# A change to a kernel

A Trainium2 kernel in raw Bass. Each change is traced through the code before it is run; then its result is given, and at the end why.

## The inputs

From the reference program:

~~~python
D_MODEL = 1024
BATCH = 1
SEQ = 128
DEPTH = 2
DEC_BATCH = 1
DEC_SEQ = 512
PAST_LEN = 128
GRID_W = 64
EPS = 1e-6
ROPE_THETA = 10000.0
QBLOCK = 128
NEG_INF = -1e30
NA_HEADS = 6
NA_DH = 64
NA_WIN_R = 8
NA_WIN_C = 16
NA_QB = NA_WIN_C
NA_KB = 2 * NA_WIN_C
NA_WIDTH = NA_HEADS * NA_DH
POOL_WINDOWS = (2, 4, 8, 16)
POOL_G = 64
POOL_WIDTH = POOL_G * len(POOL_WINDOWS)
MLA_HEADS = 6
MLA_NOPE = 64
MLA_ROPE = 32
MLA_QK = MLA_NOPE + MLA_ROPE
MLA_V = 64
MLA_Q_RANK = 256
MLA_KV_RANK = 128
MLA_WIDTH = MLA_HEADS * MLA_V
MIX_WIDTH = NA_WIDTH + POOL_WIDTH + MLA_WIDTH
IN_SPLITS = (NA_WIDTH, NA_WIDTH, NA_WIDTH, POOL_WIDTH, MLA_Q_RANK, MLA_KV_RANK, MLA_ROPE)
IN_WIDTH = sum(IN_SPLITS)
PEER_HEADS = 8
PEER_NKEYS = 128
PEER_NEXP = PEER_NKEYS * PEER_NKEYS
PEER_DKEY = 128
PEER_TOPK = 16
PEER_TOK_BLOCK = 128
kernel_name = 'hybrid_flow_backbone_step'
~~~

The reference program's inputs, by name, type and shape:

~~~text
x_prompt: float32 [1, 128, 1024]
x_sample: float32 [1, 512, 1024]
c: float32 [1, 1024]
cache_nat_k: float32 [1, 2, 128, 6, 64]
cache_nat_v: float32 [1, 2, 128, 6, 64]
cache_mla_ckv: float32 [1, 2, 128, 128]
cache_mla_krope: float32 [1, 2, 128, 32]
c_ctx: float32 [1024]
w_mod: float32 [2, 1024, 6144]
b_mod: float32 [2, 6144]
norm1: float32 [2, 1024]
norm2: float32 [2, 1024]
w_in: float32 [2, 1024, 1824]
na_q_norm: float32 [2, 64]
na_k_norm: float32 [2, 64]
na_rel_bias: float32 [2, 6, 15, 31]
pool_w: float32 [2, 4, 64, 64]
pool_scale: float32 [2, 256]
mla_cq_norm: float32 [2, 256]
mla_ckv_norm: float32 [2, 128]
mla_w_uq: float32 [2, 256, 6, 96]
mla_w_ukv: float32 [2, 128, 6, 128]
mla_q_norm: float32 [2, 96]
mla_k_norm: float32 [2, 96]
w_out: float32 [2, 1024, 1024]
peer_wq: float32 [2, 1024, 1024]
peer_subkeys: float32 [2, 2, 128, 64]
peer_u: float32 [2, 16384, 1024]
peer_v: float32 [2, 16384, 1024]
~~~

## The kernel

This version passes the check below. Parts that the changes do not touch are left out, as marked.

~~~python
import numpy as np
import concourse.bass as bass
from concourse import mybir
from contextlib import ExitStack
P = 128
D = 1024
KC = D // P
LAYERS = 2
NB = 5
CTX = NB
NKB = NB + 1
GRID_W, ROWS, STRIP = 64, 8, 16
EPS = 1e-6
HEADS = 6
DH = 64
# ... lines 16 to 21 left out
PH, NKEYS, TOPK = 8, 128, 16
# ... lines 23 to 27 left out
V_BMOD, V_N1, V_N2, V_CQ, V_CTX, V_C, V_END = 0, 48, 56, 64, 66, 74, 82
G_NQ, G_NK, G_MQ, G_MK, G_CKV, G_POOL, G_END = 0, 64, 128, 224, 320, 448, 704
CHUNK = {f"m{i}": ("mod", 512 * i, 512) for i in range(12)}
CHUNK.update(A=("in", 0, WIDTH), B=("in", WIDTH, WIDTH), C=("in", 2 * WIDTH, WIDTH),
             D=("in", 3 * WIDTH, POOL_W + QR), E=("in", 3 * WIDTH + POOL_W + QR, KVR + ROPE),
# ... lines 33 to 40 left out
U_RING, V_RING, DIAGS = 4, 4, 7
V_LAG, DIAG_LAG = 20, 18
# ... lines 43 to 63 left out
class Steps:
    def __init__(self, sem, steps):
        self.sem, self.no = sem, {step: i + 1 for i, step in enumerate(steps)}
    def at(self, step):
        return self.no[step]
    def done(self, step):
        return self.sem, self.no[step]
class Slots:
# ... lines 72 to 79 left out
    def fills(self, key):
        return self.full[self.slot(key)]
    def filled(self, key):
        return self.fills(key), self.no[key] // self.n + 1
class Banks:
    def __init__(self, full, free):
        self.full, self.free, self.n = full, free, len(full)
        self.at, self.turn, self.prior = {}, {}, {}
# ... lines 88 to 96 left out
        self.at[key], self.turn[key] = best, self.count[lead]
# ... lines 98 to 104 left out
    def fills(self, key):
        return self.full[self.lead(key)]
    def frees(self, key):
        return self.free[self.lead(key)]
    def filled(self, key):
        return self.full[self.lead(key)], self.turn[key]
# ... lines 111 to 197 left out
def tail(l, t):
# ... lines 199 to 201 left out
    for i in range(n + 1):
        if i < n:
            out += [("o", l, blocks[i], 0), ("o", l, blocks[i], 1)]
        if i:
            out += [("nT", "n2", l, blocks[i - 1])]
        if i < n:
            out += [("nx", "n2", l, blocks[i])]
# ... lines 209 to 220 left out
def row_steps(first, end):
    out = []
    for r in range(first, end):
        out += [("row", r)]
        past = r - V_LAG - 2
        if past >= 0 and past % BLOCK_ROWS == BLOCK_ROWS - 1:
            out += [("fin", past // BLOCK_ROWS), ("st", past // BLOCK_ROWS)]
    return out
def weave(first, end, mixer):
    total = sum(cost(s) for s in mixer)
    out, i, done, n = [], 0, 0.0, end - first
    for step in row_steps(first, end):
        out += [step]
        if step[0] != "row" or step[1] % TOPK == TOPK - 1:
# ... lines 235 to 248 left out
            + attention(l, items_of("na", TAILS[2])) + tail(l, 2))
def sample_back(l):
    return attention(l, items_of("na", TAILS[3])) + tail(l, 3)
def first_units(queries):
    return queries[:1] + [("top", 0)] + queries[1:2] + [("top", 1)] + queries[2:3] + [("score", 2)] + queries[3:]
# ... lines 254 to 271 stand in the diff
    plan += weave(858, 980, sample_back(1))
    plan += row_steps(980, ALL_ROWS + V_LAG + 2)
    return plan
def fills_of(step):
    kind = step[0]
    if kind == "vec":
        return [(("vec", step[1]), 1, step), (("subk", step[1]), 1, step)]
    if kind == "mrow":
        return [(("r", step[1], step[2]), 1, step)]
    if kind == "mcol" and step[2] in (0, 6):
        return [(("mc", step[1], "n1" if step[2] == 0 else "n2"), 1, ("mcol", step[1], step[2] + 3))]
    if kind == "nT":
        return [((*step[1:], hf), 1, step) for hf in range(2)]
    if kind == "pr":
# ... lines 286 to 298 left out
    if kind == "pp":
# ... lines 300 to 319 left out
    if kind == "fin":
        l, b = divmod(step[1], NB)
        return [(("g", 1, l, b, j), 1, step) for j in range(2)]
    if kind == "row" and step[1] % TOPK == TOPK - 1 and step[1] // TOPK + 3 < UNITS:
        return [(("score", step[1] // TOPK + 3), 1, ("row", step[1] + 1))]
    if kind == "top":
        return [(("score", step[1]), 1, step)]
    if kind == "score":
        return [(step, 1, ("row", 0))]
    return []
def build(nc, x_prompt, x_sample, c, c_ctx, cache_nat_k, cache_nat_v, cache_mla_ckv, cache_mla_krope,
# ... lines 331 to 335 left out
    with ExitStack() as ctx:
# ... lines 337 to 339 left out
        def sem(name):
            if name not in sems:
                sems[name] = ctx.enter_context(nc.semaphore(name))
            return sems[name]
        def family(name, n):
            return [sem(f"{name}{i}") for i in range(n)]
# ... lines 346 to 348 left out
        ML = sb("mla_qkv_or_x_and_queries", 8832)
        RI = sb("expert_rows", (U_RING + V_RING) * D)
        PQ = sb("first_queries", PH * P)
        WR = sb("weight_ring", SLOTS * KC * 512)
        SC = sb("scratch", 3776)
# ... lines 354 to 357 left out
        gate_rows = sb("gate_rows", 2 * D, parts=2)
        rows = [sb(f"vec_rows{l}", P) for l in range(LAYERS)]
# ... lines 360 to 367 left out
        ident = sb("ident", P)
# ... lines 369 to 371 left out
        AB = sb("mod_cols", 4 * 16)
# ... lines 373 to 388 left out
        def xb(b):
            if b < 2:
                return HO[:, 0:D] if b else XP[:, :]
            at = (0, 3840, 4864)[b - 2]
# ... lines 393 to 396 left out
        def pq_of(b):
            lo = (1024, 5888, 6912)[max(b - 2, 0)]
            at = PQ[:, :] if b < 2 else ML[:, lo:lo + D]
# ... lines 400 to 438 left out
        mod_row = SC[0:2, 2560:3072]
# ... lines 440 to 458 left out
        plan = whole_order()
# ... lines 460 to 463 left out
        banks = Banks(family("bank_full", 4), family("bank_free", 4))
# ... lines 465 to 467 left out
        def bank(key):
            return work[:, banks.lead(key), :]
# ... lines 470 to 475 left out
        for step in plan:
            kind = step[0]
            if kind == "nx" or kind == "pr" and step[1] != "C":
# ... lines 479 to 481 left out
            if kind == "pr" and step[1] != "C" or kind in ("up", "kv"):
# ... lines 483 to 487 left out
        stats = Slots(family("sums_ready", 4), stat_turns)
        qn_at, qn_prior, in_slot, side = {}, {}, [None] * 3, 0
        for key in qn_turns:
# ... lines 491 to 499 left out
        n2_turns = [s[1:] for s in of_kind("nx") if s[1] == "n2"]
        def prior(turns, key, n=1):
            i = turns.index(key)
            return turns[i - n] if i >= n else None
        def squares_ahead(step):
            made = {("uq", *s[1:]) if s[0] == "up" else ("ukv", *s[1:]) if s[0] == "kv" else s[1:]: i
                    for s, i in when.items() if s[0] in ("pr", "up", "kv")}
# ... lines 507 to 523 left out
        for step in plan:
# ... lines 525 to 527 left out
            if ch:
                chunk_end[ch] = step
        chunk_no = {ch: i for i, ch in enumerate(chunks)}
        next_chunk = {chunk_end[ch]: i + SLOTS for i, ch in enumerate(chunks) if i + SLOTS < len(chunks)}
        ends = [when[chunk_end[ch]] for ch in chunks]
        assert all(ends[i] < ends[i + 1] for i in range(len(ends) - 1))
# ... lines 534 to 539 stand in the diff
        k_out, v_out, latent_out, y_out = (sem(n) for n in ("k_out", "v_out", "latent_out", "y_out"))
        x_stored = family("x_stored", 4)
        setup = sem("setup")
        ROWS_CLEARED, IDENT_CLEARED, IDENTITY, SKT_CLEARED, IOTA_I, SET_UP = 2, 3, 5, 7, 8, 9
        silu_done, vec_cols = sem("silu_done"), sem("vec_cols")
        mod_ready = Steps(sem("mod_cols_ready"), [s for s in of_kind("mcol") if s[2] in (3, 9)])
# ... lines 546 to 548 left out
        tokens_scaled = Steps(sem("tokens_scaled"), [s[1:] for s in of_kind("nx")])
        keys_scaled = Steps(sem("keys_scaled"), of_kind("ks"))
        gained = Steps(sem("gain_applied"), [k for s in plan for k in (
            [s[1:]] if s[0] == "sc" and s[1] != "D" else [("uq", *s[1:])] if s[0] == "us" else
            [("ukv", *s[1:])] if s[0] == "ks" else [])])
        roped = Steps(sem("roped"), [("uq" if s[0] == "us" else "ukv", *s[1:]) for s in of_kind("us", "ks")
                                     if 1 <= s[2] < NB])
        rope_step = sem("rope_step")
        pool_in_ready = Steps(sem("pool_in_ready"), [s[2:] if s[0] == "pr" else s[1:] for s in of_kind("pr", "pp")
                                                             if s[0] == "pp" or s[1] == "D" and not pooled_later(*s[2:])])
        rope_keys = Steps(sem("rope_keys_copied"), [s[2:] for s in of_kind("pr") if s[1] == "E"])
# ... lines 560 to 567 left out
        x_updated = Steps(sem("x_updated"), of_kind("o", "fin"))
        sum_gated = sem("peer_sum_gated")
        u_in, v_in = family("u_row_in", U_RING), family("v_row_in", V_RING)
# ... lines 571 to 575 left out
        def position(key):
            unit = key[1]
            return when[("row", (unit - 3) * TOPK + TOPK - 1)] if unit > 2 else -1
        def chunk_in(ch):
            return weights_in[chunk_no[ch] % SLOTS], 16 * (chunk_no[ch] // SLOTS + 1)
        def multiplied(step):
            if step[0] == "mrow":
                return banks.filled(("r", *step[1:]))
            if step[0] == "pr":
# ... lines 585 to 599 left out
        def _(sp):
# ... lines 601 to 612 left out
            def first_weights():
                for no in range(SLOTS):
                    weights(no)
            def load_vectors(l):
                if l == 0:
                    sp.wait_ge(setup, ROWS_CLEARED)
                for a, n, src in ((V_BMOD, 48, b_mod[l]), (V_N1, KC, norm1[l]), (V_N2, KC, norm2[l]),
                                  (V_CQ, 2, mla_cq_norm[l]), (V_CTX, KC, c_ctx), (V_C, KC, c)):
                    sp.dma_start(rows[l][a:a + n, :], src.rearrange("(j p) -> j p", p=P)).then_inc(vectors_in, 16)
# ... lines 622 to 625 left out
            def load_prompt():
                sp.dma_start(XP[:, :], x_prompt).then_inc(xp_in, 16)
            def load_gains(l):
                if l:
                    sp.wait_ge(mask_added.sem, mask_added.at([k for k in biased_items if k[0] == l - 1][-1]))
                    sp.wait_ge(*banks.filled(("pv", l - 1, "na", NB - 1)))
                for a, n, src in ((G_NQ, DH, na_q_norm), (G_NK, DH, na_k_norm), (G_MQ, QK, mla_q_norm),
                                  (G_MK, QK, mla_k_norm), (G_CKV, KVR, mla_ckv_norm), (G_POOL, POOL_W, pool_scale)):
                    sp.dma_start(gains[:, a:a + n], src[l].partition_broadcast(P)).then_inc(gains_in, 16)
                sp.dma_start(w_uq, mla_w_uq[l].rearrange("(k p) n -> p k n", p=P)).then_inc(small_in, 16)
                sp.dma_start(w_ukv, mla_w_ukv[l]).then_inc(small_in, 16)
# ... lines 637 to 642 stand in the diff
            def load_cached(l):
                if l:
                    sp.wait_ge(*banks.filled(("pv", l - 1, "na", NB - 1)))
                sp.dma_start(ckc[:, :], cache_nat_k[l]).then_inc(cached_in, 16)
                sp.dma_start(ckvc[:, :], cache_mla_ckv[l]).then_inc(cached_in, 16)
# ... lines 648 to 654 left out
            def load_x(l, b):
                if b == 1:
                    sp.wait_ge(tokens_ready, NB * l + 1)
# ... lines 658 to 661 left out
                if b == 2:
                    sp.wait_ge(*banks.filled(("pv", l, "mla", NB - 1)))
# ... lines 664 to 666 left out
            def load_bias(l):
                sp.wait_ge(*banks.filled(("ukv", l, CTX)))
                sp.wait_ge(*roped.done(("ukv", l, NB - 1)))
# ... lines 670 to 688 left out
            def store_block(n):
                l, b = divmod(n, NB)
                if l == 0 and b == 0:
                    return
                sp.wait_ge(*x_updated.done(("fin", n)))
                if l == 0:
                    sp.dma_start(x_mid[(b - 1) * P:b * P, :], HO[:, b * D:(b + 1) * D]).then_inc(x_stored[b - 1], 16)
# ... lines 696 to 702 stand in the diff
                if step[0] in does:
                    does[step[0]](*step[1:])
                if step in next_chunk:
                    weights(next_chunk[step])
            sp.wait_ge(y_out, 16 * NB)
# ... lines 708 to 713 left out
        def _(pool):
            g = nc.gpsimd
            for l in range(LAYERS):
                g.memset(rows[l][:, :], 0.0).then_inc(setup, 1)
            g.memset(ident[:, :], 0.0).then_inc(setup, 1)
            g.memset(half[:, :], -0.5).then_inc(setup, 1)
            pool.wait_ge(setup, IDENT_CLEARED)
            g.affine_select(out=ident[:, :], in_=ident[:, :], compare_op=ALU.not_equal, fill=1.0,
# ... lines 722 to 727 left out
            def rstd(key, n, mul, add):
# ... lines 729 to 731 left out
                g.tensor_scalar(stat_cols(stp, key, n), stat_cols(stat, key, n), mul, add,
                                ALU.mult, ALU.add).then_inc(stat_biased, 1)
                pool.wait_ge(stat_biased, rstd_ready.at(key))
                g.tensor_tensor(stat_cols(rst, key, n), stat_cols(stp, key, n), half[:, 0:n],
                                ALU.pow).then_inc(rstd_ready.sem, 1)
            def norm(k, l, b):
                rstd((k, l, b), 1, 1.0 / D, EPS)
            def project(ch, l, b):
                if ch != "C":
                    n, mul, add = {"A": (HEADS, 1.0, DH * EPS), "B": (HEADS, 1.0 / DH, EPS),
                                   "D": (1, 1.0 / QR, EPS), "E": (1, 1.0 / KVR, EPS)}[ch]
                    rstd((ch, l, b), n, mul, add)
# ... lines 744 to 747 left out
            def rope(key):
                if not 1 <= key[2] < NB:
                    return
                b, done = key[2], roped.at(key)
# ... lines 752 to 766 left out
                g.tensor_tensor(v, v, turned, ALU.add).then_inc(roped.sem, 1)
# ... lines 768 to 772 left out
            def gather(table, ring, row_in, row_done, row):
                n = len(ring)
                if row >= n:
                    pool.wait_ge(row_done, row - n + 1)
                col = row // TOPK % 4 * TOPK + row % TOPK
                g.indirect_dma_start(ring[row % n], None, table,
                                     bass.IndirectOffsetOnAxis(ap=idx_st[:, col:col + 1], axis=0),
                                     ).then_inc(row_in[row % n], 16)
            def row_u(row):
                if row % TOPK == 0:
                    pool.wait_ge(idx_ready, row // TOPK + 1)
                gather(peer_u, u_ring, u_in, u_done, row)
            def expert_row(r):
                if r == 0:
                    for row in range(U_RING):
                        row_u(row)
# ... lines 789 to 793 left out
            does = {"nx": norm, "pr": project, "up": queries_up, "kv": keys_up, "us": rope_queries,
                    "ks": rope_keys_of, "row": expert_row}
            for step in plan:
                if step[0] in does:
                    does[step[0]](*step[1:])
        @block.scalar
        def _(sc):
            a_ = nc.scalar
            def vectors(l):
                if l == 0:
                    sc.wait_ge(vec_cols, 1)
                    a_.activation(sct[:, :], cols[:, V_CTX:V_END], ACT.Silu).then_inc(silu_done, 1)
# ... lines 806 to 808 left out
            def norm(k, l, b):
                key = (k, l, b)
                stat_free(key)
                if k == "n2":
                    sc.wait_ge(*x_updated.done(("o", l, b, 1)))
# ... lines 814 to 818 left out
                elif b == 0:
                    if l:
                        sc.wait_ge(*x_updated.done(("fin", 0)))
                        sc.wait_ge(*x_updated.done(("fin", 1)))
# ... lines 823 to 825 left out
                else:
                    if l:
                        sc.wait_ge(*x_updated.done(("fin", b)))
# ... lines 829 to 832 left out
                    elif l:
                        sc.wait_ge(*banks.filled(("n2", 0, NB - 1, 1)))
                    if l and b > 2:
                        sc.wait_ge(*banks.filled(("o", l, 0, 1)))
                        sc.wait_ge(*banks.filled(("n2", l, 0, 1)))
                    src, junk = HO[:, b * D:(b + 1) * D], xn1(l, b)
# ... lines 839 to 851 stand in the diff
                if k == "n1" and l and b:
                    sc.wait_ge(x_stored[b - 1], 16)
                sc.wait_ge(*mod_ready.done(("mcol", l, 3 if k == "n1" else 9)))
                sc.wait_ge(*banks.filled(key))
                for j in range(4):
                    kk = 4 + j
                    ga, sh = a0 + 2 * kk + cnd, a0 + 16 + 2 * kk + cnd
                    ins = a_.activation(hT(b, kk), bank(key)[:, j * P:(j + 1) * P], ACT.Identity,
                                        bias=AB[:, sh:sh + 1], scale=AB[:, ga:ga + 1])
                ins.then_inc(banks.frees(key), 1)
# ... lines 862 to 864 left out
            def project(ch, l, b):
                key = (ch, l, b)
                if ch == "C":
                    sc.wait_ge(*banks.filled(key))
                    a_.activation(v_na(b), bank(key)[:, 0:WIDTH], ACT.Copy).then_inc(banks.frees(key), 1)
                    return
                squares_free(key)
                if ch in "AB":
                    sc.wait_ge(*banks.filled(key))
                    a_.activation(sq[:, 0:WIDTH], bank(key)[:, 0:WIDTH], ACT.Square).then_inc(squares.sem, 1)
# ... lines 875 to 878 left out
                a_.activation(sq[:, 0:n], bank(key)[:, lo:lo + n], ACT.Square,
                              accum_out=stat_cols(stat, key, 1)).then_inc(stats.fills(key), 1)
            def turn(ch, l, b):
# ... lines 882 to 884 left out
                a_.activation(dst, bank(key)[:, 0:3 * P].rearrange("p (j t) -> p j t", j=3),
                              ACT.Copy).then_inc(banks.frees(key), 1)
            def cached_turn(l):
# ... lines 888 to 890 left out
                a_.activation(kn_tile(CTX)[:, 0], bank(key)[:, 0:3 * P].rearrange("p (j t) -> p j t", j=3),
                              ACT.Copy).then_inc(banks.frees(key), 1)
# ... lines 893 to 895 left out
            def latent_queries(l, b):
# ... lines 897 to 899 left out
                for j in range(2):
                    ins = a_.activation(lat_T[:, j, :], bank(key)[:, j * P:(j + 1) * P], ACT.Copy,
                                        scale=cols[:, V_CQ + j:V_CQ + j + 1])
                ins.then_inc(banks.frees(key), 1)
            def queries_up(l, b):
# ... lines 905 to 907 left out
                a_.activation(sq.rearrange("p (a n) -> p a n", a=2), pair(key)[:, :, 0:288],
                              ACT.Square).then_inc(squares.sem, 1)
            def heads_evac(name, l, b, tile):
                for part, (h0, h1) in enumerate(((0, 4), (4, 6))):
                    key = (name, l, b, part)
                    sc.wait_ge(*banks.filled(key))
                    a_.activation(tile[:, h0:h1, :],
                                  bank(key)[0:QK, 0:(h1 - h0) * P].rearrange("p (h t) -> p h t", h=h1 - h0),
                                  ACT.Copy).then_inc(banks.frees(key), 1)
            def queries_turn(l, b):
                if l and b in (1, 3):
                    sc.wait_ge(*x_updated.done(("fin", b + 1)))
# ... lines 920 to 922 left out
            def latent_keys(l, b):
# ... lines 924 to 926 left out
                a_.activation(lat_T[:, 0, :], bank(key)[:, 0:P], ACT.Copy).then_inc(banks.frees(key), 1)
# ... lines 928 to 934 left out
            def key_squares(l, b):
# ... lines 936 to 938 left out
                a_.activation(sq, qn(key), ACT.Square).then_inc(squares.sem, 1)
            def pooled(l, grp, g):
# ... lines 941 to 943 left out
                elif grp:
                    sc.wait_ge(*banks.filled(("kmt", l, CTX, 1)))
                    sc.wait_ge(*roped.done(("ukv", l, NB - 1)))
# ... lines 947 to 949 left out
                if grp:
                    a_.activation(d_T[1], pair(key)[0:POOL_G, :, :], ACT.Copy).then_inc(banks.frees(key), 1)
                else:
                    a_.activation(d_T[0], bank(key)[0:POOL_G, 0:2 * P].rearrange("p (g t) -> p g t", g=2),
                                  ACT.Copy).then_inc(banks.frees(key), 1)
            def exponentials(l, kind, b, h):
# ... lines 956 to 963 left out
                at = HEADS * rss.slot(rkey) + h
                src = bank(key) if n <= 512 else wide(key)
                a_.activation(prob[i % 2][:, 0:n], src[:, 0:n], ACT.Exp, bias=nmax[:, i % 2:i % 2 + 1],
                              accum_out=rsum[:, at:at + 1]).then_inc(banks.frees(key), 1)
            def turn_probs(l, kind, b, h):
                item = (l, kind, b, h)
                i = item_no[item]
                for part, (lo, hi) in enumerate(turn_parts(kind, b)):
                    if not turned_by_dve(item, part):
# ... lines 973 to 976 left out
                        a_.activation(prob_T[i % 2][:, lo:hi, :],
                                      bank(key)[:, 0:(hi - lo) * P].rearrange("p (k q) -> p k q", q=P),
                                      ACT.Copy).then_inc(banks.frees(key), 1)
            def mixed_turn(l, b):
                if prior(ot_turns, (l, b)):
                    sc.wait_ge(*banks.filled(("o", *prior(ot_turns, (l, b)), 1)))
                for part in range(2):
                    key = ("ot", l, b, part)
                    sc.wait_ge(*banks.filled(key))
                    a_.activation(o_T[:, 4 * part:4 * part + 4, :], bank(key).rearrange("p (k t) -> p k t", k=4),
                                  ACT.Copy).then_inc(banks.frees(key), 1)
            def queries_evac(l, t, h):
                key, n = ("q", l, t, h), len(TAILS[t])
                sc.wait_ge(*banks.filled(key))
                if n == 1:
# ... lines 992 to 996 left out
                    a_.activation(dst, bank(key)[:, 0:P], ACT.Copy).then_inc(banks.frees(key), 1)
                else:
# ... lines 999 to 1001 left out
                    a_.activation(dst, bank(key)[:, 0:n * P].rearrange("p (b t) -> p b t", b=n),
                                  ACT.Copy).then_inc(banks.frees(key), 1)
# ... lines 1004 to 1012 left out
            def diagonal(row):
# ... lines 1014 to 1016 left out
                if row >= DIAGS:
                    sc.wait_ge(v_done, row - DIAGS + 1)
                col, at = unit % 2 * TOPK + k, row % DIAGS
                a_.activation(diags[:, at * P:(at + 1) * P], ident[:, :], ACT.Copy,
                              scale=wgt[:, col:col + 1]).then_inc(diag_ready, 1)
            def expert_row(r):
# ... lines 1023 to 1030 left out
                if past >= 0 and past % BLOCK_ROWS == BLOCK_ROWS - 1:
                    n = past // BLOCK_ROWS
                    if n:
                        sc.wait_ge(*x_updated.done(("fin", n - 1)))
                    sc.wait_ge(v_done, past + 1)
                    a_.activation(block_sum[:, :], acc[:, :], ACT.Copy).then_inc(sum_copied, 1)
            does = {"vec": vectors, "nx": norm, "nT": norm_evac, "mrow": mod_row_evac, "pr": project, "tu": turn,
# ... lines 1038 to 1040 left out
                    "row": expert_row}
            for step in plan:
                if step[0] in does:
                    does[step[0]](*step[1:])
        @block.vector
        def _(dve):
# ... lines 1047 to 1049 left out
            def vectors(l):
                if l == 0:
                    dve.wait_ge(setup, SET_UP)
                key = ("vec", l)
                dve.wait_ge(*banks.filled(key))
                v_.tensor_copy(cols[:, :], bank(key)[:, 0:P]).then_inc(banks.frees(key), 1)
# ... lines 1056 to 1061 left out
                v_.tensor_copy(skT[l][64:P, NKEYS:], bank(key)[64:P, 0:P]).then_inc(banks.frees(key), 1)
            def mod_cols(l, m):
# ... lines 1064 to 1067 left out
                a0, jsh, g0 = (0, 0, V_N1) if k == "n1" else (32, 3 * KC, V_N2)
                dve.wait_ge(*banks.freed(("vec", l)))
                dve.wait_ge(*banks.filled(key))
                ps = bank(key)
                def col(j):
                    return cols[:, j:j + KC].unsqueeze(2).broadcast_to([P, KC, 2])
                def two(ap):
                    return ap.rearrange("p (j c) -> p j c", c=2)
                v_.tensor_tensor(two(AB[:, a0 + 16:a0 + 32]), two(ps[:, 0:16]), col(V_BMOD + jsh), ALU.add)
                v_.tensor_tensor(two(abt[:, :]), two(ps[:, 16:32]), col(V_BMOD + jsh + KC),
                                 ALU.add).then_inc(banks.frees(key), 1)
# ... lines 1079 to 1084 stand in the diff
                if k == "n2":
                    dst, src = xn2, xb(b)
                elif b == 0:
                    dst, src = xn1(l, 0), xb(0)
                else:
                    dst, src = xn1(l, b), HO[:, b * D:(b + 1) * D]
                v_.tensor_scalar(dst, src, stat_cols(rst, key, 1), None, ALU.mult).then_inc(tokens_scaled.sem, 1)
            def norm_evac(k, l, b):
# ... lines 1093 to 1096 left out
                dve.wait_ge(*mod_ready.done(("mcol", l, 3 if k == "n1" else 9)))
                dve.wait_ge(*banks.filled(key))
                for kk in range(4):
                    ga, sh = a0 + 2 * kk + cnd, a0 + 16 + 2 * kk + cnd
                    ins = v_.tensor_scalar(hT(b, kk), bank(key)[:, kk * P:(kk + 1) * P],
                                           AB[:, ga:ga + 1], AB[:, sh:sh + 1], ALU.mult, ALU.add)
                ins.then_inc(banks.frees(key), 1)
            def head_sums(key, view):
# ... lines 1105 to 1107 left out
                v_.tensor_reduce(stat_cols(stat, key, HEADS), view, AX.X, ALU.add).then_inc(stats.fills(key), 1)
# ... lines 1109 to 1116 left out
            def per_head(key, dst, src, h0, n):
                r = stat_cols(rst, key, 8)[:, h0:h0 + n]
                return v_.tensor_tensor(dst, src, r.unsqueeze(2).broadcast_to(list(src.shape)), ALU.mult)
            def gain_mul(key, view, g0, n):
                g = gains[:, g0:g0 + n]
                if len(view.shape) == 3:
                    g = g.unsqueeze(1).broadcast_to(list(view.shape))
                dve.wait_ge(gains_in, 96 * (key[1] + 1))
                v_.tensor_tensor(view, view, g, ALU.mult).then_inc(gained.sem, 1)
            def project(ch, l, b):
# ... lines 1127 to 1138 left out
            def pool_part(l, b):
                key = ("pp", l, b)
                dve.wait_ge(*banks.filled(key))
                v_.tensor_copy(pool_in[:, b - 1, :], bank(key)[:, 0:POOL_W]).then_inc(banks.frees(key), 1)
                dve.wait_ge(*banks.freed(key))
                dve.sem_inc(pool_in_ready.sem, 1)
            def scale(ch, l, b):
# ... lines 1146 to 1148 left out
                if ch in "AB":
                    rows_ = heads(qn(key)[:, 0:WIDTH])
                    per_head(key, rows_, heads(bank(key)[:, 0:WIDTH]), 0, HEADS).then_inc(banks.frees(key), 1)
# ... lines 1152 to 1155 left out
                v_.tensor_scalar(qn(key)[:, 0:n], bank(key)[:, lo:lo + n], stat_cols(rst, key, 1),
                                 None, ALU.mult).then_inc(banks.frees(key), 1)
# ... lines 1158 to 1162 left out
            def scale_queries(l, b):
# ... lines 1164 to 1170 left out
                ins.then_inc(banks.frees(key), 1)
                dve.wait_ge(*banks.freed(key))
                gain_mul(key, q, G_MQ, QK)
            def assemble(l, b):
# ... lines 1175 to 1181 left out
                ins.then_inc(banks.frees(key), 1)
# ... lines 1183 to 1197 left out
            def pooled(l, g, b):
# ... lines 1199 to 1201 left out
                v_.tensor_tensor(HO[:, b * D + a0:b * D + a0 + 2 * POOL_G], bank(key)[:, 0:2 * POOL_G],
                                 gains[:, G_POOL + 2 * POOL_G * g:G_POOL + 2 * POOL_G * (g + 1)],
                                 ALU.mult).then_inc(banks.frees(key), 1)
            def score_maxima(l, kind, b, h):
# ... lines 1206 to 1210 left out
                if kind == "na" and b > 0:
# ... lines 1212 to 1219 left out
                    v_.tensor_tensor(loc, loc, bv, ALU.add).then_inc(bias_added.sem, 1)
# ... lines 1221 to 1223 left out
                    v_.tensor_tensor(loc, loc, mv.broadcast_to([P, m, ROWS, STRIP]),
                                     ALU.add).then_inc(mask_added.sem, 1)
# ... lines 1226 to 1230 left out
            def turn_probs(l, kind, b, h):
                item = (l, kind, b, h)
                i = item_no[item]
                for part, (lo, hi) in enumerate(turn_parts(kind, b)):
                    if turned_by_dve(item, part):
# ... lines 1236 to 1239 left out
                        v_.tensor_copy(prob_T[i % 2][:, lo:hi, :],
                                       bank(key)[:, 0:(hi - lo) * P].rearrange("p (k q) -> p k q", q=P)
                                       ).then_inc(banks.frees(key), 1)
            def head_values(l, kind, b, h):
# ... lines 1244 to 1246 left out
                at = HEADS * rss.slot(rkey)
                dve.wait_ge(*banks.filled(key))
                v_.reciprocal(rinv[:, :], rsum[:, at:at + HEADS]).then_inc(inv_ready.sem, 1)
                dve.wait_ge(*inv_ready.done(rkey))
                a0 = b * D + (0 if kind == "na" else WIDTH + POOL_W)
                v_.tensor_tensor(heads(HO[:, a0:a0 + WIDTH]), heads(bank(key)[:, 0:WIDTH]),
                                 rinv[:, :].unsqueeze(2).broadcast_to([P, HEADS, DH]),
                                 ALU.mult).then_inc(banks.frees(key), 1)
            def mixer_out(l, b, j):
# ... lines 1256 to 1260 left out
                if prior(of_o, step):
                    dve.wait_ge(*x_updated.done(prior(of_o, step)))
                dve.wait_ge(*banks.filled(gkey))
                dve.wait_ge(*banks.filled(step))
                v_.tensor_copy(gated, bank(gkey)).then_inc(banks.frees(gkey), 1)
                dve.wait_ge(*banks.freed(gkey))
                v_.tensor_tensor(gated, bank(step), gated, ALU.mult).then_inc(banks.frees(step), 1)
                xs = xb(b)[:, j * 512:(j + 1) * 512]
                dve.wait_ge(*banks.freed(step))
                v_.tensor_tensor(xs, xs, gated, ALU.add).then_inc(x_updated.sem, 1)
            of_o = of_kind("o")
            TOP_STEPS = 14
            def topk(unit):
# ... lines 1274 to 1282 left out
                v_.tensor_copy(tk["scores"], bank(key)[:, 0:2 * NKEYS]).then_inc(banks.frees(key), 1)
# ... lines 1284 to 1341 left out
                nums = tk["sif"].rearrange("p (s a) -> p s a", s=2).unsqueeze(2).broadcast_to([P, 2, 16, 16])
# ... lines 1343 to 1345 left out
                step(v_.tensor_reduce(tk["pick"], hot3, AX.X, ALU.add))
                yield
                after_step()
                step(v_.scalar_tensor_tensor(out=tk["flat"], in0=tk["pick"][:, 0:16], scalar=float(NKEYS),
                                             in1=tk["pick"][:, 16:32], op0=ALU.mult, op1=ALU.add))
# ... lines 1351 to 1354 left out
                v_.tensor_scalar(idx_st[:, of_unit(unit)], tk["flat"], float(layer * NEXP), None,
                                 ALU.add).then_inc(idx_ready, 1)
# ... lines 1357 to 1370 left out
            def finish(n):
                l, b = divmod(n, NB)
                dve.wait_ge(sum_copied, n + 1)
                for j in range(2):
                    key, part = ("g", 1, l, b, j), block_sum[:, j * 512:(j + 1) * 512]
                    dve.wait_ge(*banks.filled(key))
                    v_.tensor_tensor(part, part, bank(key), ALU.mult).then_inc(banks.frees(key), 1)
# ... lines 1378 to 1380 left out
                v_.tensor_tensor(out, xb(b), block_sum[:, :], ALU.add).then_inc(x_updated.sem, 1)
            ahead = [iter(())]
            def expert_row(r):
# ... lines 1384 to 1388 left out
                if r < ALL_ROWS:
                    if r % BLOCK_ROWS == 0:
                        dve.wait_ge(tokens_ready, r // BLOCK_ROWS + 1)
                    dve.wait_ge(u_in[r % U_RING], 16 * (r // U_RING + 1))
                    col = unit % 2 * TOPK + k
                    v_.tensor_tensor_reduce(out=u_ring[r % U_RING], in0=u_ring[r % U_RING], in1=tokens[:, :], scale=1.0,
                                            scalar=0.0, op0=ALU.mult, op1=ALU.add,
                                            accum_out=dots[:, col:col + 1]).then_inc(u_done, 1)
# ... lines 1397 to 1403 stand in the diff
            for step in plan:
                if step[0] in does:
                    does[step[0]](*step[1:])
        @block.tensor
        def _(pe):
            t_ = nc.tensor
# ... lines 1410 to 1413 left out
            def transposes(key, views):
                dst = empty(key)
                for j, v in enumerate(views):
                    n = v.shape[1]
                    ins = t_.transpose(dst[0:n, j * P:(j + 1) * P], v, ident[:, :])
                ins.then_inc(banks.fills(key), 1)
            def vectors(l):
# ... lines 1421 to 1423 left out
                transposes(("vec", l), [rows[l][:, :]])
# ... lines 1425 to 1431 left out
            def mod_rows(l, m):
# ... lines 1433 to 1437 left out
                for kk in range(KC):
                    ins = t_.matmul(dst[0:2, :], sct[:, :].rearrange("p (c k) -> p k c", c=2)[:, kk, :], wt[:, kk, :],
                                    start=kk == 0, stop=kk == KC - 1)
                ins.then_inc(banks.fills(key), 1)
            def mod_columns(l, m):
# ... lines 1443 to 1446 left out
                for g in range(4):
                    col = (4 * j + g) * 2
                    ins = t_.transpose(dst[:, col:col + 2], mod_row[:, g * P:(g + 1) * P], ident[0:2, 0:2])
                if j == 3:
                    ins.then_inc(banks.fills(key), 1)
            def project(name, l, b):
# ... lines 1453 to 1459 left out
                for kk in range(KC):
                    ins = t_.matmul(dst[:, lo:n], hT(b, kk), wt[:, kk, lo:n], start=kk == 0, stop=kk == KC - 1)
                ins.then_inc(banks.fills(key), 1)
            def pool_part(l, b):
# ... lines 1464 to 1468 left out
                ins.then_inc(banks.fills(key), 1)
# ... lines 1470 to 1480 left out
            def queries_up(l, b):
# ... lines 1482 to 1490 left out
                ins.then_inc(banks.fills(key), 1)
# ... lines 1492 to 1512 left out
            def keys_up(l, b):
# ... lines 1514 to 1521 left out
                ins.then_inc(banks.fills(key), 1)
            def pool_sums(l, grp, g):
# ... lines 1524 to 1542 left out
                ins.then_inc(banks.fills(key), 1)
            def pooled(l, g, b):
# ... lines 1545 to 1552 left out
                ins.then_inc(banks.fills(key), 1)
            def scores(l, kind, b, h):
# ... lines 1555 to 1581 left out
                for col, first, m in spans:
                    ins = t_.matmul(dst[:, col:col + m * P], lhs, tile(first, m)[lo:lo + n, :, pick, :], start=True,
                                    stop=True)
                ins.then_inc(banks.fills(key), 1)
# ... lines 1586 to 1591 left out
            def head_values(l, kind, b, h):
# ... lines 1593 to 1605 left out
                for k, kb in enumerate(blocks):
                    val = v_mla(kb)[:, h, :] if kind == "mla" else v_na(kb)[:, h * DH:(h + 1) * DH]
                    ins = t_.matmul(dst[:, h * DH:(h + 1) * DH], prob_T[item_no[item] % 2][:, k, :], val,
                                    start=k == 0, stop=k == len(blocks) - 1)
                ins.then_inc(banks.fills(key) if h == HEADS - 1 else attended.sem, 1)
# ... lines 1611 to 1615 left out
                for hf in range(2):
                    transposes(("ot", l, b, hf), [mixed(b, 4 * hf + j) for j in range(4)])
            def gate(which, l, b, j):
                key, m, cnd = ("g", which, l, b, j), (10 if which else 4) + j, min(b, 1)
                dst = empty(key)
# ... lines 1621 to 1632 stand in the diff
                wt, dst = chunk_view(chunk_no[ch]), empty(key)
                pe.wait_ge(*banks.freed(("ot", l, b, 0)))
                pe.wait_ge(*banks.freed(("ot", l, b, 1)))
                pe.wait_ge(*chunk_in(ch))
                for kk in range(KC):
                    ins = t_.matmul(dst, o_T[:, kk, :], wt[:, kk, :], start=kk == 0, stop=kk == KC - 1)
                ins.then_inc(banks.fills(key), 1)
            h_blocks = HO[:, :].rearrange("p (b k t) -> p b k t", b=NB, k=KC)
            def queries(l, t, h):
# ... lines 1642 to 1648 left out
                for kk in range(KC):
                    ins = t_.matmul(dst[:, 0:len(blocks) * P], wt[:, kk, (h % 4) * P:(h % 4 + 1) * P],
                                    h_blocks[:, blocks[0]:blocks[-1] + 1, kk, :], start=kk == 0, stop=kk == KC - 1)
                ins.then_inc(banks.fills(key), 1)
            def peer_scores(unit):
                l, b, h = unit // (NB * PH), unit // PH % NB, unit % PH
# ... lines 1655 to 1658 left out
                t_.matmul(dst[:, 0:2 * NKEYS], pq_of(b)[:, h, :], skT[l][:, :], start=True,
                          stop=True).then_inc(banks.fills(key), 1)
            def finish(n):
                l, b = divmod(n, NB)
                for j in range(2):
                    gate(1, l, b, j)
            def expert_row(r):
                unit, k = divmod(r, TOPK)
                if r < ALL_ROWS and r % BLOCK_ROWS == 0:
                    pe.wait_ge(u_done, r)
                    for kk in range(KC):
                        ins = t_.transpose(tokens[:, kk * P:(kk + 1) * P], hT(r // BLOCK_ROWS % NB, kk), ident[:, :])
                    ins.then_inc(tokens_ready, 1)
                row = r - V_LAG
                if 0 <= row < ALL_ROWS:
                    n, first = divmod(row, BLOCK_ROWS)
                    if first == 0 and n:
                        pe.wait_ge(sum_copied, n)
                    pe.wait_ge(diag_ready, row + 1)
                    pe.wait_ge(v_in[row % V_RING], 16 * (row // V_RING + 1))
                    at = row % DIAGS
                    for hf in range(2):
                        ins = t_.matmul(acc[:, hf * 512:(hf + 1) * 512], diags[:, at * P:(at + 1) * P],
                                        v_ring[row % V_RING][:, hf * 512:(hf + 1) * 512],
# ... lines 1683 to 1686 left out
            does = {"vec": vectors, "mrow": mod_rows, "mcol": mod_columns, "nT": block_turn, "pr": project, "pp": pool_part, "tu": turn,
# ... lines 1688 to 1694 left out
def _tables():
# ... lines 1696 to 1704 left out
    at = (np.arange(ROWS)[None, :, None] * GRID_W + np.arange(4)[:, None, None] * STRIP
# ... lines 1706 to 1718 left out
        key = (s - 1) * STRIP + np.arange(SPAN)
# ... lines 1720 to 1765 left out
~~~

## The check

Each version is built for the chip and then run in the instruction-level simulator with its race detector on. The run must end, and the outputs must be finite and agree with the reference within bounds. A version can fail by a data race, a semaphore race, a deadlock, NaN or inf, wrong values, a read of memory that it has not written, or a refusal by the build. The simulator fills memory that was never written with NaN and refuses most reads of bytes that still belong to an earlier tile.

## Change 1, to the kernel above

~~~diff
--- before.py
+++ after.py
@@ -254,18 +254,18 @@
 def whole_order():
     square, turn = norm1(0, GROUP[0])
     end = tail(0, 0)
-    plan = [("lv", 0), ("lxp",), ("w0",), ("vec", 0), ("lx",), ("lg", 0), ("k0",), ("lc", 0)]
+    plan = [("lv", 0), ("lxp",), ("w0",), ("vec", 0), ("lgb", 0, 0), ("lgb", 0, 1), ("lx",), ("lg", 0), ("k0",), ("lc", 0)]
     plan += [square] + modulation(0, 0, 4) + [turn] + heads_of_prompt(0)
     plan += blend(prompt_attention(0), modulation(0, 4, 12) + norm1(0, GROUP[1]))
     plan += [("lcv", 0)] + end[:-PH] + first_units(end[-PH:])
     plan += weave(0, 92, heads_of(0, GROUP[1]) + first_sample_block(0))
     plan += weave(92, 218, sample_middle(0))
     plan += weave(218, 340, sample_back(0))
-    plan += [("lv", 1), ("vec", 1), ("lg", 1), ("lc", 1)]
+    plan += [("lv", 1), ("vec", 1), ("lg", 1), ("lc", 1), ("lgb", 1, 0)]
     plan += weave(340, 408, modulation(1, 0, 10))
     plan += weave(408, 592, norm1(1, (0, 1, 2)) + heads_of(1, (0, 1, 2)) + pooling_of(1, 0) + prompt_attention(1)
                   + tail(1, 0) + [("lcv", 1)])
-    plan += row_steps(592, 640 + 24)
+    plan += row_steps(592, 640 + 24) + [("lgb", 1, 1)]
     plan += weave(664, 640 + 94, modulation(1, 10, 12) + norm1(1, (3, 4)) + heads_of(1, (3, 4))
                   + first_sample_block(1))
     plan += weave(734, 858, sample_middle(1))
@@ -534,6 +534,7 @@
         xp_in, xs_in, vectors_in, subkeys_in, gains_in, const_in = (
             sem(n) for n in ("x_prompt_in", "x_sample_in", "vectors_in", "subkeys_in", "gains_in", "const_in"))
         x_in, x1_in = sem("x_to_norm_in"), sem("x_sample_first_in")
+        gate_bias_in = sem("gate_bias_in")
         cached_in, cached_v_in, small_in, bias_in = (
             sem(n) for n in ("cached_in", "cached_v_in", "small_in", "bias_in"))
         weights_in = family("weights_in", SLOTS)
@@ -637,6 +638,12 @@
                 sp.dma_start(ropes, t_rope.rearrange("b p (s n) -> p b s n", s=2)).then_inc(small_in, 16)
                 sp.dma_start(poolw[0:POOL_G, :].rearrange("c (g d) -> c g d", g=4),
                              pool_w[l].rearrange("g c d -> c g d")).then_inc(small_in, 16)
+            def load_gate_bias(l, which):
+                if l:
+                    sp.wait_ge(*x_updated.done(("fin", NB - 1) if which else ("o", 0, NB - 1, 1)))
+                at = (3 * which + 2) * D
+                sp.dma_start(gate_rows[:, which * D:(which + 1) * D],
+                             b_mod[l, at:at + D].partition_broadcast(2)).then_inc(gate_bias_in, 16)
             def load_constants():
                 sp.dma_start(mpp[:, :], t_pool_prompt).then_inc(const_in, 16)
                 sp.dma_start(masks[:, :], t_mask).then_inc(const_in, 16)
@@ -696,7 +703,7 @@
                 else:
                     dst = y_prompt if b == 0 else y_sample[(b - 1) * P:b * P, :]
                     sp.dma_start(dst, xb(b)).then_inc(y_out, 16)
-            does = {"w0": first_weights, "lv": load_vectors, "lxp": load_prompt, "lg": load_gains,
+            does = {"w0": first_weights, "lv": load_vectors, "lxp": load_prompt, "lg": load_gains, "lgb": load_gate_bias,
                     "k0": load_constants, "lc": load_cached, "lcv": load_cached_values, "lx": load_sample, "lX": load_x, "lb": load_bias,
                     "sc": store_keys, "pr": store_values, "st": store_block}
             for step in plan:
@@ -839,13 +846,10 @@
                 a_.activation(junk, src, ACT.Square, accum_out=stat_cols(stat, key, 1)).then_inc(stats.fills(key), 1)
             def mod_row_evac(l, m):
                 key = ("r", l, m)
+                if m in (4, 5, 10, 11):
+                    return
                 sc.wait_ge(*banks.filled(key))
-                if m in (4, 5, 10, 11):
-                    at = (m % 2) * 512 + (D if m > 5 else 0)
-                    dst = gate_rows[:, at:at + 512]
-                else:
-                    dst = mod_row
-                a_.activation(dst, bank(key)[0:2, :], ACT.Copy).then_inc(banks.frees(key), 1)
+                a_.activation(mod_row, bank(key)[0:2, :], ACT.Copy).then_inc(banks.frees(key), 1)
             def norm_evac(k, l, b):
                 key = (k, l, b, 1)
                 cnd, a0 = min(b, 1), 0 if k == "n1" else 32
@@ -1079,6 +1083,14 @@
                 dve.wait_ge(*banks.freed(key))
                 v_.scalar_tensor_tensor(out=two(AB[:, a0:a0 + 16]), in0=two(abt[:, :]), scalar=1.0,
                                         in1=col(g0), op0=ALU.add, op1=ALU.mult).then_inc(mod_ready.sem, 1)
+            def gate_row(l, m):
+                if m not in (4, 5, 10, 11):
+                    return
+                key, which = ("r", l, m), int(m > 5)
+                row = gate_rows[:, which * D + (m % 2) * 512:which * D + (m % 2) * 512 + 512]
+                dve.wait_ge(gate_bias_in, 16 * (2 * l + 1 + which))
+                dve.wait_ge(*banks.filled(key))
+                v_.tensor_tensor(row, bank(key)[0:2, :], row, ALU.add).then_inc(banks.frees(key), 1)
             def norm(k, l, b):
                 key = (k, l, b)
                 dve.wait_ge(*rstd_ready.done(key))
@@ -1397,7 +1409,7 @@
                 if k == 1 and 1 <= unit <= UNITS:
                     weights(unit - 1)
                 next(ahead[0], None)
-            does = {"vec": vectors, "mcol": mod_cols, "nx": norm, "nT": norm_evac, "pr": project, "pp": pool_part, "sc": scale,
+            does = {"vec": vectors, "mcol": mod_cols, "mrow": gate_row, "nx": norm, "nT": norm_evac, "pr": project, "pp": pool_part, "sc": scale,
                     "up": queries_up, "us": scale_queries, "kv": assemble, "ks": scale_keys, "py": pooled,
                     "s": score_maxima, "pt": turn_probs, "pv": head_values, "o": mixer_out, "top": whole_topk,
                     "fin": finish, "row": expert_row}
@@ -1621,12 +1633,7 @@
                 pe.wait_ge(*banks.freed(("r", l, m)))
                 at = which * D + j * 512
                 t_.matmul(dst, ident[0:2, cnd:cnd + 1].broadcast_to([2, P]), gate_rows[:, at:at + 512],
-                          start=True, stop=False)
-                for g in range(4):
-                    row = V_BMOD + (5 if which else 2) * KC + 4 * j + g
-                    ins = t_.matmul(dst[:, g * P:(g + 1) * P], ident[:, row:row + 1].broadcast_to([P, P]),
-                                    rows[l][:, :], start=False, stop=g == 3)
-                ins.then_inc(banks.fills(key), 1)
+                          start=True, stop=True).then_inc(banks.fills(key), 1)
             def mixer_out(l, b, j):
                 key, ch = ("o", l, b, j), (l, f"o{j}", tail_of(b))
                 gate(0, l, b, j)
~~~

### Trace

1. The diff, hunk by hunk.
 - `whole_order`: adds `("lgb",0,0)`, `("lgb",0,1)` after `("vec",0)`, `("lgb",1,0)` after `("lc",1)`, and `("lgb",1,1)` after `row_steps(592, 664)`.
 - Semaphores: one new semaphore, `gate_bias_in`.
 - sp: `load_gate_bias` writes half of `gate_rows` (2 partitions by 1024) by DMA, +16 on `gate_bias_in`; the `does` table gains `lgb`.
 - scalar: `mod_row_evac` returns for m in 4, 5, 10, 11 and otherwise writes `mod_row`.
 - vector: `gate_row` adds bank `("r",l,m)` into `gate_rows` in place and frees the bank; `does` gains `mrow`.
 - tensor: `gate` drops four bias matmuls on `rows[l]` and keeps one with `start=True, stop=True`.

2. Source indices. `at = (3 * which + 2) * D` gives 2048 for which 0 and 5120 for which 1. Chunk `m{i}` starts at `512 * i`: m=4 at 2048, m=5 at 2560, m=10 at 5120, m=11 at 5632. The destination `which * D + (m % 2) * 512` gives 0, 512, 1024, 1536, and `gate` reads `which * D + j * 512` for j=0,1. The old bias rows were 16 and 40 of 128 elements, which are 2048 and 5120. Bias and product line up.

3. Are the new operands legal? `tensor_tensor` reads one PSUM operand `[2,512]` and one SBUF operand `[2,512]`, and writes SBUF. The Trainium skill's PSUM page allows the Vector engine one tensor input from PSUM, so this satisfies it. Output and `in1` are exactly the same elements, with no shifted overlap. Both start at partition 0. The DMA touches SBUF and DRAM only. The remaining matmul has K=2 and writes 512 columns, one bank. It is a complete group, so `start=True, stop=True` leaves nothing for later matmuls to add.

4. Does the bank handoff survive the move from scalar to vector? PE fills `("r",l,m)`. For m=4 scalar now returns without a wait or an increment, and vector does `dve.wait_ge(*banks.filled(key))` and one `.then_inc(banks.frees(key), 1)`. Exactly one free per fill remains. `gate` still has `pe.wait_ge(*banks.freed(("r", l, m)))`, which now orders it behind the vector write of `gate_rows`. That closes the product side. For the other m, scalar alone frees, since `gate_row` returns before waiting.

5. Are layer 1 overwrites of `gate_rows` held off? For `lgb(1,0)`, sp waits for `x_updated` of `("o",0,4,1)`. That vector step waited on `banks.filled(gkey)`, so the last layer 0 gate matmul on the first half had finished. For `lgb(1,1)` sp waits for `("fin",4)`. `finish` waits on both gate banks for block 4 before its final add. This read-before-overwrite question closes for both halves.

6. Could those waits deadlock? `row_steps` emits `fin` when `past = r - 20 - 2` ends a block of 128 rows. Past 639 occurs at r=661, inside 592 to 663, so `("fin",4)` precedes `lgb(1,1)` in the plan. `("o",0,4,1)` belongs to a tail of layer 0, ahead of row 340 and `lgb(1,0)`. Vector meets the m=10, 11 waits only in `weave(664, ...)`, after both the `fin` and the load. At the beginning, sp reaches both layer 0 loads before the modulation steps. No cycle appears in the printed lines.

7. The semaphore values, by hand. Vector waits `dve.wait_ge(gate_bias_in, 16 * (2 * l + 1 + which))`: 16 for (0,0), 32 for (0,1), 48 for (1,0), 64 for (1,1). The loads come in the same order. The totals 32, 48 and 64 each need every load issued up to that point, provided the next load is not yet issued.
 - 48: `lgb(1,1)` is issued only after `("fin",4)`, a vector step following m=4 and m=5 of layer 1 in vector's own order. The fourth load cannot contribute to that wait.
 - 64: no later load exists.
 - 32: the third load waits for the last layer 0 output, which follows the layer 0 modulation. It cannot contribute either.
 - 16: the question is whether the second load can contribute. It is examined next.

8. At the start sp runs `("lgb", 0, 0)` and then `("lgb", 0, 1)`. In `load_gate_bias` the only wait is under `if l:`, so with l=0 both DMAs are issued consecutively with nothing between them. Both end in `.then_inc(gate_bias_in, 16)`. The vector wait for m=4 of layer 0 is `gate_bias_in >= 16`, while up to 32 increments may be arriving.

9. Does the shared sp queue make the first 16 belong to the first load? The Trainium skill's DMA page says completion is not FIFO per issuing engine, and that with two DMAs in flight on one semaphore a wait for the first can be filled by early engine completions of the second. A possible mix is 8 from load 0 and 8 from load 1. On HWDGE the case is sharper: a `[2,1024]` transfer uses a k dividing its slow dimension of 2, if both sides carry that dimension. With k=2, the sequencer writes 14 immediately for each load, giving 28 before either load need have landed. By its count alone, the wait for 16 can then be met before `gate_rows` is written.

10. Is there another wait that orders the second load after the first, or vector after both? `gate_row` has only the wait above and `banks.filled(("r",0,4))`. The latter comes from PE matmuls on `sct` and a weight chunk, neither of which waits on `gate_bias_in` in the printed lines. Left-out lines of `mod_rows` cannot refer to this new semaphore, since the diff shows every use of it. The m=10 wait for 32 comes after m=4. Nothing here closes the suspicion about the count of 16.

11. How would it appear? Timing would probably have both tiny loads landed long before m=4, so numbers could be right. The race detector nevertheless examines which increments can meet the wait. Nearby printed code splits in-flight streams (`x_stored[b - 1]`, `u_in[r % U_RING]`, `weights_in[chunk_no[ch] % SLOTS]`), and `gain_mul` waits for the whole 96 per layer. The 16-of-32 wait departs from that form.

12. Remaining places. Dropping the read of `rows[l]` in `gate` removes a dependency and adds none. `mod_row` is still written by scalar alone. The next vector step after `gate_row` reads other buffers, and the following write to another half of a `gate_rows` row does not overlap.

13. Weighing. Addresses, bank counts, layer 1 overwrites and progress all close. The one fault is the first `gate_bias_in` wait for 16, which increments of two unordered DMAs can meet. It follows from issue order on every schedule, so a semaphore race is the forecast. Silent success is possible only if the detector treats same-queue DMA completions as ordered.

Verdict before the run: it fails with a semaphore race (chance of passing: 9 in 100).

### Result

The version failed with a semaphore race.

~~~text
SemaphoreRace: DVE (I-16079) waits for semaphore $120 gate_bias_in >= 16, which can be met by SP (I-63) (incremented it to 16) and also by SP (I-64) (incremented it to 32): on hardware the wait may pass after either.
~~~

## Trying a fix

Steps 7 to 10 found it: SP (I-63) and SP (I-64) are the layer 0 loads of the two halves, issued back to back. Either can supply increments to the DVE (I-16079) wait for `gate_bias_in` >= 16. Each half needs its own semaphore, which also keeps both loads in flight.

~~~diff
--- before.py
+++ after.py
@@ -535,5 +535,5 @@
             sem(n) for n in ("x_prompt_in", "x_sample_in", "vectors_in", "subkeys_in", "gains_in", "const_in"))
         x_in, x1_in = sem("x_to_norm_in"), sem("x_sample_first_in")
-        gate_bias_in = sem("gate_bias_in")
+        gate_bias_in = family("gate_bias_in", 2)
         cached_in, cached_v_in, small_in, bias_in = (
             sem(n) for n in ("cached_in", "cached_v_in", "small_in", "bias_in"))
@@ -644,5 +644,5 @@
                 at = (3 * which + 2) * D
                 sp.dma_start(gate_rows[:, which * D:(which + 1) * D],
-                             b_mod[l, at:at + D].partition_broadcast(2)).then_inc(gate_bias_in, 16)
+                             b_mod[l, at:at + D].partition_broadcast(2)).then_inc(gate_bias_in[which], 16)
             def load_constants():
                 sp.dma_start(mpp[:, :], t_pool_prompt).then_inc(const_in, 16)
@@ -1089,5 +1089,5 @@
                 key, which = ("r", l, m), int(m > 5)
                 row = gate_rows[:, which * D + (m % 2) * 512:which * D + (m % 2) * 512 + 512]
-                dve.wait_ge(gate_bias_in, 16 * (2 * l + 1 + which))
+                dve.wait_ge(gate_bias_in[which], 16 * (l + 1))
                 dve.wait_ge(*banks.filled(key))
                 v_.tensor_tensor(row, bank(key)[0:2, :], row, ALU.add).then_inc(banks.frees(key), 1)
~~~

Each semaphore now receives one load per layer, so its waits are 16 and 32. The layer 1 load of each half waits on `x_updated` from a vector step that follows the layer 0 gate waits, so its increments cannot meet them. One more semaphore is used, and the name `gate_bias_in0` collides with no printed name. The remaining risk is a fault hidden behind the first one, in the moved bank release or a left-out wait; it looks small. Chance of passing: 90 in 100.

The patched version passed the check.

The pass confirms that one semaphore per half cures the fault: each layer 0 wait now counts one load, and both loads may still overlap. Nothing of the change is given up beyond one more semaphore. The layer 0 count of 16 is safe because each half's second load waits for `x_updated` from a vector step after that wait; the layer 1 count of 32 needs both loads of its half. The patched version was not run on a chip. No other printed place needs the same mend.

## Why change 1 failed

The rule that decides the case comes from the Trainium skill's DMA page: completion is not FIFO per issuing engine, and a shared count does not tell which of two DMAs in flight has landed. Before the change no DMA wrote `gate_rows`. Scalar alone filled it, and the bank release ordered `gate` behind that write.

The count alone does not show that bytes of the first half have landed.

The trace in hindsight. The forecast of the trace was right, by the real cause. Step 8 decided it, with step 9 supplying the rule and step 10 excluding another wait. The recount agrees with the thresholds of step 7, the source offsets of step 2 and the `fin` of block 4 at r=661 in step 6. The k=2 figure in step 9 was conditional on the shape of the access patterns and stays not run. Step 10 argued about left-out lines of `mod_rows`, soundly, since the diff would show any use of a new semaphore. The result settles the doubt in step 13 about same-queue DMAs: the checker does not treat the completions of these two loads as ordered. The patched version's pass supports steps 2 to 6 in the simulator.

To carry over. When a change adds several DMA loads that count on one semaphore, check for each wait below the final total how the later loads are ordered. A later load is safe when it is ordered after the wait, or after the completion of the loads that the wait counts. If it is ordered after neither, the wait does not identify its load, even when one engine issued both.
